# A change to a kernel

A Trainium2 kernel in raw Bass. Each change is traced through the code before it is run; then its result is given, and at the end why.

## The inputs

From the reference program:

~~~python
D_MODEL = 1024
BATCH = 1
SEQ = 2048
DEPTH = 1
CHUNK = 64
HEAD_DIM = 64
A_HEADS = 8
A_WIDTH = A_HEADS * HEAD_DIM
LEFT_CHUNKS = 8
BAND = (LEFT_CHUNKS + 1) * CHUNK
MAX_REL = 128
B_HEADS = 4
B_QK_DIM = HEAD_DIM
B_V_DIM = 2 * HEAD_DIM
B_WIDTH = B_HEADS * B_V_DIM
MIX_WIDTH = A_WIDTH + B_WIDTH
IN_WIDTH = 3 * A_WIDTH + 2 * (B_HEADS * 2 * B_QK_DIM) + B_WIDTH
ROPE_THETA = 500000.0
ROPE_DIM = B_QK_DIM // 4
Q_BLOCK = 128
N_EXPERTS = 32
TOP_K = 4
D_EXPERT = D_MODEL
SWIGLU_LIMIT = 7.0
SWIGLU_ALPHA = 1.702
EPS = 1e-6
NEG_INF = -1e30
N_MOD = 6
kernel_name = "hybrid_chunked_diffattn_moe_block"
_drawn_inputs = setup_inputs
def setup_inputs(seed: int = 0) -> dict:
    key = jax.random.key(seed)
    ks = jax.random.split(key, 24)
    f32 = jnp.float32
    nrm = lambda k, shp, sc: jax.random.normal(k, shp, f32) * sc
    x = nrm(ks[0], (BATCH, SEQ, D_MODEL), 1.0)
    c = nrm(ks[1], (BATCH, D_MODEL), 1.0)
    offset = jax.random.randint(ks[2], (BATCH, 1), 0, SEQ, dtype=jnp.int32)
    positions = (jnp.arange(SEQ, dtype=jnp.int32)[None, :] + offset).astype(jnp.int32)
    return {
        "x": x,
        "c": c,
        "positions": positions,
        "w_ada": nrm(ks[3], (DEPTH, D_MODEL, N_MOD * D_MODEL), 0.5 * D_MODEL ** -0.5),
        "b_ada": nrm(ks[4], (DEPTH, N_MOD * D_MODEL), 0.02),
        "g_mix_norm": 1.0 + nrm(ks[5], (DEPTH, D_MODEL), 0.02),
        "w_in": nrm(ks[6], (DEPTH, D_MODEL, IN_WIDTH), D_MODEL ** -0.5),
        "rel_bias": nrm(ks[7], (DEPTH, A_HEADS, 2 * MAX_REL + 1), 0.5),
        "lambda_q1": nrm(ks[8], (DEPTH, B_QK_DIM), 0.1),
        "lambda_k1": nrm(ks[9], (DEPTH, B_QK_DIM), 0.1),
        "lambda_q2": nrm(ks[10], (DEPTH, B_QK_DIM), 0.1),
        "lambda_k2": nrm(ks[11], (DEPTH, B_QK_DIM), 0.1),
        "g_subln": 1.0 + nrm(ks[12], (DEPTH, B_V_DIM), 0.02),
        "w_out": nrm(ks[13], (DEPTH, MIX_WIDTH, D_MODEL), MIX_WIDTH ** -0.5),
        "g_ffn_norm": 1.0 + nrm(ks[14], (DEPTH, D_MODEL), 0.02),
        "w_router": nrm(ks[15], (DEPTH, D_MODEL, N_EXPERTS), D_MODEL ** -0.5),
        "b_router": nrm(ks[16], (DEPTH, N_EXPERTS), 0.01),
        "w_gate_up": nrm(ks[17], (DEPTH, N_EXPERTS, D_MODEL, 2 * D_EXPERT), D_MODEL ** -0.5),
        "b_gate_up": nrm(ks[18], (DEPTH, N_EXPERTS, 2 * D_EXPERT), 0.02),
        "w_down": nrm(ks[19], (DEPTH, N_EXPERTS, D_EXPERT, D_MODEL), D_EXPERT ** -0.5),
        "b_down": nrm(ks[20], (DEPTH, N_EXPERTS, D_MODEL), 0.02),
        "g_final": 1.0 + nrm(ks[21], (D_MODEL,), 0.02),
    }
def setup_inputs(seed=0):
    import zlib
    import numpy as np
    out = dict(_drawn_inputs(seed))
    spreads = {}
    factors = {'g_mix_norm': 8.0,
     'rel_bias': 3.832,
     'lambda_q1': 4.527,
     'lambda_k1': 8.0,
     'lambda_q2': 200.0,
     'g_subln': 21.577,
     'g_ffn_norm': 3.436,
     'b_router': 4.693,
     'b_gate_up': 8.0,
     'b_down': 39.611,
     'g_final': 20.142,
     'lambda_k2': 3.482}
    for name, (base, spread) in spreads.items():
        noise = np.random.default_rng([zlib.crc32(name.encode()), seed]).standard_normal(out[name].shape)
        drawn = base * np.exp(spread * noise) if base else spread * noise
        out[name] = __import__('jax').numpy.asarray(drawn.astype(out[name].dtype))
    for name, factor in factors.items():
        out[name] = (out[name] * factor).astype(out[name].dtype)
    return out
~~~

## The kernel

This version passes the check below. Parts that the changes do not touch are left out, as marked.

~~~python
from contextlib import ExitStack
import numpy as np
import concourse.bass as bass
from concourse import mybir
P = 128
D = 1024
KT = D // P
SEQ = 2048
NT = SEQ // P
NG4 = SEQ // 512
NMOD = 6
HD = 64
# ... lines 13 to 18 left out
BAND_T = 5
BAND = BAND_T * P
MAX_REL = 128
RELW = 2 * MAX_REL + 1
# ... lines 23 to 30 stand in the diff
NEG = -1e30
LAM0 = 0.8 - 0.6
ROPE_HALF = 8
SCALE = HD ** -0.5
F32 = mybir.dt.float32
F32R = mybir.dt.float32r
I32 = mybir.dt.int32
# ... lines 38 to 41 left out
class Chain:
    def __init__(self, eng, sem, base=0):
        self.eng, self.sem, self.base, self.n = eng, sem, base, 0
# ... lines 45 to 48 left out
    def link(self, ins):
        self.add(ins)
        self.eng.wait_ge(self.sem, self.base + self.n)
def hold(eng, started, *waits):
    values = [(s, v if isinstance(v, int) else eng.to_reg(v)) for s, v in waits]
    eng.wait_ge(started, 1)
    for s, v in values:
        eng.wait_ge(s, v)
def build_program(nc, io):
    with ExitStack() as top:
        persistent = top
        def sb(ctx, name, shape, dt=F32):
            return ctx.enter_context(nc.sbuf_tensor(name, shape, dt))
        taken = []
        def sem(name):
            taken.append(nc.alloc_semaphore(name=name))
            return taken[-1]
        bank = [top.enter_context(nc.psum_tensor(f"bank{i}", [P, 512], F32)) for i in range(8)]
        ident = sb(persistent, "ident", [P, P])
        loaded = sem("constants_loaded")
        mod_d, o_d, acc_d, h2_d, list_d, toe_d = (
# ... lines 70 to 74 left out
        table = sb(persistent, "tile_table", [1, 128], I32)
# ... lines 76 to 86 left out
def stage1(nc, io, sb, sem, bank, ident, loaded, mod_d, toe_d, hT, cosT, sinT, rot):
    NCH = NMOD * D // 512
    with ExitStack() as ctx:
# ... lines 90 to 108 left out
        kh = sb(ctx, "kh", [P, SEQ])
# ... lines 110 to 126 left out
        xt_mm = sem("x_transposed")
# ... lines 128 to 133 left out
        pch = sem("stage1_pool_chain")
        toe_out = sem("toeplitz_stored")
        bias_out = sem("bias_tiles_stored")
        with nc.Block() as block:
            @block.sync
            def _(sp):
# ... lines 140 to 159 left out
            def _(pe):
                pe.wait_ge(c_rdy, 1)
                for n in range(NCH):
# ... lines 163 to 165 left out
                    for k in range(KT):
                        mm = pe.matmul(bank[n % 2][0:1, :], cact[:, k:k + 1], wada[:, n % 2, k, :],
                                       start=(k == 0), stop=(k == KT - 1))
                    mm.then_inc(m_mm, 1)
                    if n < 4:
                        pe.wait_ge(m_add, n + 1)
                        for j in range(4):
                            mm = pe.matmul(bank[2][:, 4 * n + j:4 * n + j + 1],
# ... lines 174 to 298 left out
def stage2(nc, io, sb, sem, bank, ident, o_d, toe_d, hT, cosT, sinT, rot):
    with ExitStack() as ctx:
# ... lines 301 to 308 left out
        PT = sb(ctx, "PT", [P, 4, 512])
# ... lines 310 to 321 left out
        go = sem("stage2_go")
        sconst = sem("stage2_constants")
        lamch, lam_dots, lam_exp = sem("lambda_chain"), sem("lambda_dots"), sem("lambda_exponentials")
        for group in ("A", "B"):
# ... lines 326 to 427 left out
            with nc.Block() as block:
# ... lines 429 to 548 left out
                def _(pool):
# ... lines 550 to 560 left out
                def _(dve):
# ... lines 562 to 574 left out
                    with dve.Fori(0, UNITS) as u:
                        ch = Chain(dve, s["dch"], u * PER)
                        for n in range(8):
                            cols = slice(n % 4 * 512, (n % 4 + 1) * 512)
                            raw, tmp = PT[:, n % 2, :], PT[:, 2 + n % 2, :]
# ... lines 580 to 591 left out
                        for step in range(NT + 1):
                            if step < NT:
# ... lines 594 to 598 left out
                                for c in range(2):
                                    for j, (kt, n) in enumerate(pieces):
# ... lines 601 to 608 left out
                                        cs = (kt - k0) * P
# ... lines 610 to 645 left out
def half(t):
# ... lines 647 to 650 left out
def stage3(nc, io, sb, sem, bank, ident, mod_d, o_d, acc_d, h2_d, list_d, table):
    with ExitStack() as ctx:
# ... lines 653 to 664 left out
        sq = sb(ctx, "sq3", [P, D])
# ... lines 666 to 672 left out
        iota = sb(ctx, "iota_e", [P, NE])
# ... lines 674 to 680 left out
        ex = sb(ctx, "ex", [P, 2, TOPK])
        es = sb(ctx, "es", [P, 2])
        oh = sb(ctx, "oh", [P, 2, TOPK, NE])
        M = sb(ctx, "M", [P, 2, NE])
        macc = sb(ctx, "macc", [P, NE])
        base = sb(ctx, "base", [P, 2, NE])
        ohs = sb(ctx, "ohs", [P, TOPK, NE])
# ... lines 688 to 696 stand in the diff
            "go", "constants_in", "weights_in", "oT_product", "oT_copied", "mix_product",
            "x1_ready", "squares_summed", "h2_ready", "h2T_product", "h2T_copied", "logits_product",
            "logits_copied", "exponentials", "max_negated", "onehots_ready", "ranks_product", "counts_added",
            "slots_ready", "pads_ready", "pool_chain", "prefilled",
# ... lines 701 to 703 left out
        o_in, x_in, acc_out, h2_out, scat = (
            [sem(f"s3_{n}{i}") for i in range(2)] for n in ("o_in", "x_in", "acc_stored", "h2_stored", "scattered"))
        NEARLY, NF, NM, NB = 7, 4, 5, 6
        with nc.Block() as block:
            @block.sync
            def _(sp):
                sp.dma_start(wout[:, :, :], io["w_out"].rearrange("(k p) n -> p k n", p=P)).then_inc(win, 16)
                for dst, src in ((gtm, mod_d[:, 2 * D:3 * D]), (sh2, mod_d[:, 3 * D:4 * D]),
                                 (g2s, mod_d[:, 4 * D:5 * D]), (g2, io["g_ffn_norm"])):
                    sp.dma_start(dst[:, :], src.broadcast_to([P, D])).then_inc(cin, 16)
                sp.dma_start(gsub[:, :], io["g_subln"].broadcast_to([P, P])).then_inc(cin, 16)
                sp.dma_start(br[:, :], io["b_router"].broadcast_to([P, NE])).then_inc(cin, 16)
                sp.dma_start(iota[:, :], io["iota_e"].broadcast_to([P, NE])).then_inc(cin, 16)
                sp.dma_start(eoff[:, :], io["expert_offset"].broadcast_to([P, NE])).then_inc(cin, 16)
                sp.dma_start(tri[:, :], io["tri"]).then_inc(cin, 16)
# ... lines 719 to 729 left out
            def _(pe):
                pe.wait_ge(cin, 176)
                pe.wait_ge(ini, 3)
                def step(t, b, early, front, middle, back):
                    if front:
                        pe.wait_ge(o_in[b], 16 * half(t - b) + 16)
                        pe.wait_ge(on_ok, B_HEADS * (t + 1))
                        for h in range(2):
                            wait(pe, oT_ev, 2 * t - 1 + h)
                            for j in range(4):
                                k = 4 * h + j
                                mm = pe.transpose(bank[h][:, j * P:(j + 1) * P], ot[:, b, k * P:(k + 1) * P],
# ... lines 742 to 745 left out
                        for h in range(2):
                            wait(pe, x1_ok, 2 * t - 1 + h)
                            for k in range(KT):
                                mm = pe.matmul(bank[2 + h][:, :], oT[:, b, k, :], wout[:, k, h * 512:(h + 1) * 512],
                                               start=(k == 0), stop=(k == KT - 1))
                            mm.then_inc(mix_mm, 1)
                    if middle:
                        c, tm = 1 - b, t - 1
                        pe.wait_ge(h2_ok, tm + 1)
                        for h in range(2):
                            wait(pe, hT_ev, 2 * tm - 1 + h)
                            for j in range(4):
                                k = 4 * h + j
                                mm = pe.transpose(bank[4 + h][:, j * P:(j + 1) * P], h2[:, c, k * P:(k + 1) * P],
# ... lines 760 to 763 left out
                        for k in range(KT):
                            mm = pe.matmul(bank[6][:, 0:NE], h2T[:, c, k, :], wr[:, k, :],
# ... lines 766 to 778 left out
            def _(act):
                def step(t, b, early, front, middle, back):
# ... lines 781 to 789 left out
                    if front:
                        act.wait_ge(x1_ok, 2 * t + 2)
                        wait(act, h2_ok, t)
                        act.activation(sq[:, :], xt[:, b, :], ACT.Square, accum_out=st[:, 0:1]).then_inc(sq_ok, 1)
                        act.wait_ge(ms_ok, t + 1)
                        act.activation(st[:, 2:3], st[:, 1:2], ACT.Sqrt).then_inc(rt_ok, 1)
                    if middle:
                        c, tm = 1 - b, t - 1
                        for h in range(2):
                            act.wait_ge(hT_mm, 2 * tm + 1 + h)
                            wait(act, lg_mm, tm - 1)
                            act.activation(h2T[:, c, 4 * h:4 * h + 4, :].rearrange("p a b -> p (a b)"),
                                           bank[4 + h][:, :], ACT.Copy).then_inc(hT_ev, 1)
                        act.wait_ge(nv_ok, tm + 1)
                        act.activation(ex[:, c, :], v8[:, c, 0:TOPK], ACT.Exp, bias=nv[:, c:c + 1],
                                       accum_out=es[:, c:c + 1]).then_inc(ex_ok, 1)
                pipelined(act, step)
            @block.gpsimd
            def _(pool):
# ... lines 809 to 822 stand in the diff
                        hold(pool, go, (x1_ok, 2 * t + 2))
                        pool.dma_start(acc_d[bass.ds(t * P, P), :], xt[:, b, :]).then_inc(acc_out[b], 16)
                        hold(pool, go, (h2_ok, t + 1))
                        pool.dma_start(h2_d[bass.ds(t * P, P), :], h2[:, b, :]).then_inc(h2_out[b], 16)
                    if back:
                        tb = t - 2
                        hold(pool, go, (slot_ok, tb + 1))
                        for k in range(TOPK):
# ... lines 831 to 834 left out
                for b in range(2):
                    pool.wait_ge(acc_out[b], 8 * NT)
                    pool.wait_ge(h2_out[b], 8 * NT)
                    pool.wait_ge(scat[b], 8 * NT * TOPK)
            @block.vector
            def _(dve):
                dve.wait_ge(cin, 176)
                dve.memset(ones[:, :], 1.0).then_inc(ini, 1)
                dve.memset(macc[:, :], 0.0).then_inc(ini, 1)
                dve.sem_inc(macc_ok, 1)
                dve.tensor_scalar(g2s[:, :], g2s[:, :], 1.0, None, ALU.add).then_inc(ini, 1)
                dve.wait_ge(ini, 3)
                dve.tensor_tensor(g2[:, :], g2[:, :], g2s[:, :], ALU.mult).then_inc(ini, 1)
                dve.tensor_scalar(gsub[:, :], gsub[:, :], 1.0 - LAM0, None, ALU.mult).then_inc(ini, 1)
                dve.wait_ge(ini, 5)
                dve.wait_ge(pref, 48)
                def step(t, b, early, front, middle, back):
                    if early:
                        ch = Chain(dve, che1, (t + 1) * NEARLY)
                        c = 1 - b
                        dve.wait_ge(o_in[c], 16 * half(t + 1 - c) + 16)
                        heads = ot[:, c, AW:D].rearrange("p (h d) -> p h d", h=B_HEADS)
                        ch.link(dve.tensor_scalar(osq[:, 0, :, :], heads, -2.0 ** 100, 2.0 ** 100, ALU.max, ALU.min))
                        ch.link(dve.scalar_tensor_tensor(osq[:, 1, :, :], osq[:, 0, :, :], 2.0 ** -80,
                                                         osq[:, 0, :, :], ALU.mult, ALU.mult))
                        ch.link(dve.tensor_reduce(hs[:, 0, :], osq[:, 1, :, :], AX, ALU.add))
                        ch.link(dve.tensor_scalar(hs[:, 3, :], hs[:, 0, :], 2.0 ** 48, 2.0 ** -40, ALU.is_le, ALU.mult))
# ... lines 862 to 866 left out
                        for h in range(B_HEADS):
                            dve.scalar_tensor_tensor(heads[:, h, :], heads[:, h, :], hs[:, 4, h:h + 1], gsub[:, :],
                                                     ALU.mult, ALU.mult).then_inc(on_ok, 1)
                        assert ch.n == NEARLY
                    if front:
                        ch = Chain(dve, chf, t * NF)
                        dve.wait_ge(x_in[b], 16 * half(t - b) + 16)
                        for h in range(2):
                            cs = slice(h * 512, (h + 1) * 512)
# ... lines 876 to 908 left out
                    if back:
                        tb = t - 2
                        ch = Chain(dve, chb, tb * NB)
                        wait(dve, scat[b], 16 * TOPK * half(tb - b))
# ... lines 913 to 915 left out
                        ch.link(dve.tensor_tensor(base[:, b, :], bank[7][:, 0:NE], eoff[:, :], ALU.add))
                        ch.link(dve.tensor_scalar(tokc[:, :], tokc[:, :], float(P), None, ALU.add))
                        dve.tensor_tensor(macc[:, :], macc[:, :], M[:, b, :], ALU.add).then_inc(macc_ok, 1)
                        for k in range(TOPK):
                            ch.link(dve.tensor_tensor_reduce(ohs[:, k, :], oh[:, b, k, :], base[:, b, :], 1.0, 0.0,
                                                             ALU.mult, ALU.add, slotf[:, b, k:k + 1]))
                        dve.tensor_copy(slot[:, b, :], slotf[:, b, :]).then_inc(slot_ok, 1)
                        assert ch.n == NB
# ... lines 924 to 1142 stand in the diff
    with ExitStack() as ctx:
        xf = sb(ctx, "xf", [P, R, D])
        yf = sb(ctx, "yf", [P, R, D])
        sq = sb(ctx, "sq5", [P, D])
# ... lines 1147 to 1151 left out
        cin, ss_ok, f_ok, vch, ms_ok, rt_ok = (sem(f"s5_{n}") for n in (
            "gain_in", "squares_summed", "result_ready", "vector_chain", "mean_square", "root"))
        x_in, f_out = ([sem(f"s5_{n}{i}") for i in range(R)] for n in ("rows_in", "result_stored"))
        with nc.Block() as block:
            @block.sync
            def _(sp):
                sp.dma_start(gf[:, :], io["g_final"].broadcast_to([P, D])).then_inc(cin, 16)
                with sp.Fori(0, NT // R) as i:
                    for j in range(R):
                        sp.wait_ge(f_ok, R * i)
                        sp.dma_start(xf[:, j, :], acc_d[bass.ds((i * R + j) * P, P), :]).then_inc(x_in[j], 16)
            @block.scalar
            def _(act):
# ... lines 1165 to 1172 left out
            def _(dve):
# ... lines 1174 to 1186 left out
            def _(pool):
# ... lines 1188 to 1194 left out
def shape_constants():
# ... lines 1196 to 1198 left out
    for base in (0, HD):
        for f in range(ROPE_HALF):
            lo, hi = base + f, base + ROPE_HALF + f
# ... lines 1202 to 1211 left out
def kernel(**inputs):
# ... lines 1213 to 1215 left out
    arrays = {
        "x": g["x"][0],
        "c_col": np.ascontiguousarray(g["c"].reshape(KT, P).T),
        "g_mix_col": np.ascontiguousarray(g["g_mix_norm"].reshape(KT, P).T),
        "positions": g["positions"],
        "w_ada": g["w_ada"][0], "b_ada": g["b_ada"],
        "w_in": g["w_in"][0],
        "rel_rev": np.ascontiguousarray(g["rel_bias"][0, :, ::-1]),
        "lambdas": np.concatenate([g["lambda_q1"], g["lambda_k1"], g["lambda_q2"], g["lambda_k2"]]),
        "g_subln": g["g_subln"],
# ... lines 1226 to 1232 stand in the diff
    }
    nc = _bacc.Bacc("TRN2", target_bir_lowering=False, num_devices=1)
    io = {n: nc.dram_tensor(f"in_{n}", a.shape, mybir.dt.from_np(a.dtype), kind="ExternalInput").ap()
          for n, a in arrays.items()}
    for n, shape in (("mod_scratch", (1, NMOD * D)), ("o_scratch", (SEQ, D)), ("acc_scratch", (ROWS, D)),
                     ("h2_scratch", (ROWS, D)), ("list_scratch", (NE * CAP, 2)), ("toe_scratch", (A_HEADS, TOE)),
                     ("bias_scratch", (A_HEADS, P, TOE))):
        io[n] = nc.dram_tensor(n, shape, F32, kind="Internal").ap()
    io["out"] = nc.dram_tensor("out_0", (SEQ, D), F32, kind="ExternalOutput").ap()
# ... lines 1242 to 1244 left out
~~~

## The check

Each version is built for the chip and then run in the instruction-level simulator with its race detector on. The run must end, and the outputs must be finite and agree with the reference within bounds. A version can fail by a data race, a semaphore race, a deadlock, NaN or inf, wrong values, a read of memory that it has not written, or a refusal by the build. The simulator fills memory that was never written with NaN and refuses most reads of bytes that still belong to an earlier tile.

## Change 1, to the kernel above

~~~diff
--- before.py
+++ after.py
@@ -23,8 +23,10 @@
 TOE = BAND + P - 1
 NE = 32
 TOPK = 4
-CAP = SEQ
-ROWS = SEQ + P
+TOK = 320
+CAP = -(-SEQ // TOK) * TOK + TOK
+PADS = CAP * NE // P
+ROWS = SEQ + PADS
 ALPHA = 1.702
 LIMIT = 7.0
 EPS = 1e-6
@@ -688,9 +690,8 @@
         slotf = sb(ctx, "slotf", [P, 2, TOPK])
         slot = sb(ctx, "slot", [P, 2, TOPK], I32)
         pay = sb(ctx, "pay", [P, 2, TOPK, 2])
-        padl = sb(ctx, "padl", [P, CAP * NE // P, 2])
+        padl = sb(ctx, "padl", [P, PADS, 2])
         cnt = sb(ctx, "cnt", [P, 4, NE])
-        cnti = sb(ctx, "cnti", [P, NE], I32)
         (go, cin, win, oT_mm, oT_ev, mix_mm, x1_ok, sq_ok, h2_ok, hT_mm, hT_ev, lg_mm, lg_ok,
          ex_ok, nv_ok, oh_ok, rk_mm, macc_ok, slot_ok, pads, pch, pref, ini, chf, chm,
          chb, che, cmm, tab_ok, on_ok, ms_ok, rt_ok, oms_ok, ort_ok, che1) = (sem(f"s3_{n}") for n in (
@@ -809,14 +810,14 @@
                 ch = Chain(pool, pch)
                 padi = padl[:, :, :].bitcast(I32)
                 ch.link(pool.memset(padl[:, :, :], 0.0))
-                pool.iota(padi[:, :, 0].rearrange("p (a b) -> p a b", b=P), [[0, CAP * NE // P // P], [1, P]],
-                          base=SEQ, channel_multiplier=0).then_inc(pads, 1)
+                pool.iota(padi[:, :, 0], [[1, PADS]], base=SEQ, channel_multiplier=0).then_inc(pads, 1)
                 ch.link(pool.memset(sq[:, :], 0.0))
-                pool.dma_start(acc_d[SEQ:ROWS, :], sq[:, :]).then_inc(pref, 16)
-                pool.dma_start(h2_d[SEQ:ROWS, :], sq[:, :]).then_inc(pref, 16)
+                for dst in (acc_d, h2_d):
+                    for i in range(PADS // P):
+                        pool.dma_start(dst[SEQ + i * P:SEQ + (i + 1) * P, :], sq[:, :]).then_inc(pref, 16)
                 pool.wait_ge(pads, 1)
                 pool.dma_start(list_d.rearrange("(p a) b -> p a b", p=P), padl[:, :, :]).then_inc(pref, 16)
-                pool.wait_ge(pref, 48)
+                pool.wait_ge(pref, 16 * (1 + 2 * PADS // P))
                 pool.sem_inc(go, 1)
                 def step(t, b, early, front, middle, back):
                     if front:
@@ -924,219 +925,299 @@
                 pipelined(dve, step)
                 ch = Chain(dve, che)
                 dve.wait_ge(cmm, 1)
-                ch.link(dve.tensor_scalar(cnt[:, 0, :], bank[7][:, 0:NE], float(P - 1), None, ALU.add))
-                ch.link(dve.tensor_copy(cnti[:, :], cnt[:, 0, :]))
-                ch.link(dve.tensor_scalar(cnti[:, :], cnti[:, :], 7, None, ALU.arith_shift_right))
-                ch.link(dve.tensor_copy(cnt[:, 1, :], cnti[:, :]))
-                ch.link(dve.tensor_scalar(cnt[:, 1, :], cnt[:, 1, :], 1.0, None, ALU.max))
+                ch.link(dve.tensor_copy(cnt[:, 0, :], bank[7][:, 0:NE]))
+                ch.link(dve.memset(cnt[:, 1, :], 1.0))
+                for j in range(1, CAP // TOK):
+                    ch.link(dve.scalar_tensor_tensor(cnt[:, 1, :], cnt[:, 0, :], float(j * TOK), cnt[:, 1, :],
+                                                     ALU.is_gt, ALU.add))
                 ch.link(dve.tensor_tensor_scan(cnt[:, 2, :], ones[:, 0:NE], cnt[:, 1, :], 0.0, ALU.mult, ALU.add))
                 ch.link(dve.tensor_tensor(cnt[:, 3, :], cnt[:, 2, :], cnt[:, 1, :], ALU.subtract))
                 ch.link(dve.tensor_copy(table[0:1, 0:NE], cnt[0:1, 1, :]))
                 ch.link(dve.tensor_copy(table[0:1, NE:2 * NE], cnt[0:1, 3, :]))
                 ch.link(dve.tensor_copy(table[0:1, 2 * NE:2 * NE + 1], cnt[0:1, 2, NE - 1:NE]))
 def stage4(nc, io, sb, sem, bank, ident, mod_d, acc_d, h2_d, list_d, table):
+    RAW, SPL = 3, 3
+    UPT, PPT = 12, 6
+    MT = D // P
+    subs = [(s, min(P, TOK - s * P)) for s in range(-(-TOK // P))]
+    NS = len(subs)
+    NX = 2 * NS
     with ExitStack() as ctx:
-        wgu = sb(ctx, "wgu", [P, 2, KT, 2 * D])
-        wd = sb(ctx, "wd", [P, KT, D])
-        bgu = sb(ctx, "bgu", [P, 2 * D])
+        raw = sb(ctx, "raw", [P, RAW, 2, KT, 256])
+        hi = [sb(ctx, f"w_hi{i}", [P, 2048], F32R) for i in range(SPL)]
+        lo = [sb(ctx, f"w_lo{i}", [P, 2048], F32R) for i in range(SPL)]
+        xg = sb(ctx, "xg", [P, NS, D])
+        x_hi = sb(ctx, "x_hi", [P, KT, TOK], F32R)
+        x_lo = sb(ctx, "x_lo", [P, KT, TOK], F32R)
+        a_hi = sb(ctx, "a_hi", [P, MT, TOK], F32R)
+        a_lo = sb(ctx, "a_lo", [P, MT, TOK], F32R)
+        a = sb(ctx, "a", [P, 2, TOK])
+        gate = sb(ctx, "gate", [P, TOK])
+        sig = sb(ctx, "sig", [P, TOK])
+        up = sb(ctx, "up", [P, TOK])
+        bgu = sb(ctx, "bgu", [P, NE * 2 * MT])
+        bcur = sb(ctx, "bcur", [P, 2 * MT])
         bd = sb(ctx, "bd", [P, D])
         gtf = sb(ctx, "gtf", [P, D])
-        xg = sb(ctx, "xg", [P, D])
-        xT = sb(ctx, "xT", [P, KT, P])
-        gate = sb(ctx, "gate", [P, 512])
-        sig = sb(ctx, "sig", [P, 512])
-        up = sb(ctx, "up", [P, 512])
-        a = sb(ctx, "a", [P, D])
-        aT = sb(ctx, "aT", [P, KT, P])
-        y = sb(ctx, "y", [P, D])
-        idn = sb(ctx, "idn", [P, 2])
-        idc = sb(ctx, "idc", [P, 2])
+        y = sb(ctx, "y", [P, NS, D])
+        idn = sb(ctx, "idn", [P, NS, 2])
+        idc = sb(ctx, "idc", [P, NS, 2])
         pidx = sb(ctx, "pidx", [P, 1])
-        (go, cin, wd_in, bg_in, bd_in, gu_mm, g_ev, tx_mm, tx_ev, a_ok, ta_mm, ta_ev, y_mm, y_ok,
-         li, xg_in, sc, idc_ok, sig_ok, gate_ok, gch, pch, tab) = (sem(f"s4_{n}") for n in (
-            "go", "constants_in", "down_in", "bias_gu_in", "bias_d_in", "gate_up_product",
-            "gate_up_read", "x_transposed", "xT_copied", "act_ready", "act_transposed", "aT_copied",
-            "down_product", "y_ready", "list_in", "rows_gathered", "scattered", "ids_current",
-            "sigmoid_ready", "gate_ready", "vector_chain", "pool_chain", "tab"))
-        gu_in = [sem(f"s4_gate_up_in{i}") for i in range(2)]
-        NG = 6
+        (go, cin, bd_in, gu_mm, g_ev, tx_mm, xhi_ok, xlo_ok, a_ok, ahi_ok, alo_ok, dn_mm, yb_ok, y_ok,
+         hi_ok, lo_ok, li, xg_in, sc, idc_ok, sig_ok, gch, bc_ok, pch,
+         cleared) = (sem(f"s4_{n}") for n in (
+            "go", "constants_in", "bias_down_in", "gate_up_product", "gate_up_read", "x_transposed",
+            "x_high", "x_low", "act_ready", "act_high", "act_low", "down_product", "down_read", "y_ready",
+            "weights_high", "weights_low", "list_in", "rows_gathered", "scattered", "ids_current",
+            "sigmoid_ready", "vector_chain", "bias_current", "pool_chain", "rows_cleared"))
+        raw_in = [sem(f"s4_raw_in{i}") for i in range(RAW)]
+        NG = 2 * MT
+        LO0 = 2 * RAW
         def expert_tiles(eng, e):
-            n = eng.value_load(table[0:1, bass.ds(e, 1)], min_val=1, max_val=CAP // P)
-            b = eng.value_load(table[0:1, bass.ds(e + NE, 1)], min_val=0, max_val=TOPK * NT + NE)
+            n = eng.value_load(table[0:1, bass.ds(e, 1)], min_val=1, max_val=CAP // TOK)
+            b = eng.value_load(table[0:1, bass.ds(e + NE, 1)], min_val=0, max_val=TOPK * SEQ // TOK + NE)
             return n, b
+        def over_tiles(eng, tile):
+            with eng.Fori(0, NE) as e:
+                n, before = expert_tiles(eng, e)
+                with eng.Fori(0, n) as r:
+                    tile(e, r, before + r)
+        def total_tiles(eng):
+            return eng.value_load(table[0:1, 2 * NE:2 * NE + 1], min_val=NE, max_val=TOPK * SEQ // TOK + NE)
+        def split_views(u):
+            slot, half_ = (u // 2) % RAW, u % 2
+            h, l = hi[u % SPL], lo[u % SPL]
+            if u < MT:
+                src = raw[:, slot, :, :, half_ * P:(half_ + 1) * P].rearrange("p o k n -> p (o k) n")
+                return src, h[:, :].rearrange("p (a n) -> p a n", n=P), l[:, :].rearrange("p (a n) -> p a n", n=P)
+            src = raw[:, slot, half_, :, :].rearrange("p k n -> p (k n)")
+            return src, h[:, :], l[:, :]
+        def raw_arrived(eng, u, g):
+            p = u // 2
+            eng.wait_ge(raw_in[p % RAW], 32 * (2 * g + p // RAW) + 32)
         with nc.Block() as block:
             @block.sync
             def _(sp):
+                def load_pair(e, p, g):
+                    sp.wait_ge(lo_ok, UPT * g + 2 * p + 2)
+                    slot = p % RAW
+                    if p < 4:
+                        for o in range(2):
+                            c0 = o * D + p * 256
+                            sp.dma_start(raw[:, slot, o, :, :], io["w_gate_up"][bass.ds(e, 1), :, c0:c0 + 256]
+                                         .rearrange("o (k p) n -> p (o k) n", p=P)).then_inc(raw_in[slot], 16)
+                    else:
+                        for kh in range(2):
+                            sp.dma_start(raw[:, slot, kh, :, :].rearrange("p k n -> p (k n)")
+                                         .rearrange("p (k n) -> p k n", n=512),
+                                         io["w_down"][bass.ds(e, 1), kh * 512:(kh + 1) * 512,
+                                                      (p - 4) * 512:(p - 3) * 512]
+                                         .rearrange("o (k p) n -> p (o k) n", p=P)).then_inc(raw_in[slot], 16)
+                def tile(e, r, g):
+                    for p in range(PPT):
+                        load_pair(e, p, g)
+                        if p == 0:
+                            sp.wait_ge(y_ok, NX * g)
+                            sp.dma_start(bd[:, :], io["b_down"][bass.ds(e, 1), :].broadcast_to([P, D])).then_inc(bd_in, 16)
+                sp.dma_start(bgu[:, :], io["b_gate_up_col"]).then_inc(cin, 16)
                 sp.dma_start(gtf[:, :], mod_d[:, 5 * D:6 * D].broadcast_to([P, D])).then_inc(cin, 16)
                 sp.dma_start(pidx[:, :], io["partition_index"]).then_inc(cin, 16)
-                def load_gu(e, b):
-                    sp.dma_start(wgu[:, b, :, :], io["w_gate_up"][bass.ds(e, 1), :, :]
-                                 .rearrange("o (k p) n -> p (o k) n", p=P)).then_inc(gu_in[b], 16)
-                def load_down(e):
-                    before = sp.value_load(table[0:1, bass.ds(e + NE, 1)], min_val=0, max_val=TOPK * NT + NE)
-                    sp.wait_ge(g_ev, 4 * before)
-                    sp.dma_start(bgu[:, :], io["b_gate_up"][bass.ds(e, 1), :].broadcast_to([P, 2 * D])).then_inc(bg_in, 16)
-                    sp.wait_ge(y_mm, 2 * before)
-                    sp.dma_start(wd[:, :, :], io["w_down"][bass.ds(e, 1), :, :]
-                                 .rearrange("o (k p) n -> p (o k) n", p=P)).then_inc(wd_in, 16)
-                    sp.wait_ge(y_ok, 2 * before)
-                    sp.dma_start(bd[:, :], io["b_down"][bass.ds(e, 1), :].broadcast_to([P, D])).then_inc(bd_in, 16)
-                load_gu(0, 0)
-                with sp.Fori(0, NE // 2 - 1) as i:
-                    for b in range(2):
-                        load_down(2 * i + b)
-                        load_gu(2 * i + b + 1, 1 - b)
-                load_down(NE - 2)
-                load_gu(NE - 1, 1)
-                load_down(NE - 1)
+                over_tiles(sp, tile)
+                total = total_tiles(sp)
+                for p in range(2):
+                    load_pair(NE - 1, p, total)
             @block.tensor
             def _(pe):
-                def transpose_x(g, h, slot):
-                    pe.wait_ge(xg_in, 16 * g + 16)
-                    for j in range(4):
-                        k = 4 * h + j
-                        mm = pe.transpose(bank[slot][:, j * P:(j + 1) * P], xg[:, k * P:(k + 1) * P], ident[:, :])
+                def transpose_x(g, j):
+                    s, h = j // 2, j % 2
+                    if not (isinstance(g, int) and j == 0):
+                        pe.wait_ge(xlo_ok, NX * g + j)
+                    for i in range(4):
+                        k = 4 * h + i
+                        mm = pe.transpose(bank[7][:, i * P:(i + 1) * P], xg[:, s, k * P:(k + 1) * P], ident[:, :])
                     mm.then_inc(tx_mm, 1)
-                def transpose_a(g, h, slot):
-                    pe.wait_ge(a_ok, 2 * g + h + 1)
-                    for j in range(4):
-                        k = 4 * h + j
-                        mm = pe.transpose(bank[slot][:, j * P:(j + 1) * P], a[:, k * P:(k + 1) * P], ident[:, :])
-                    mm.then_inc(ta_mm, 1)
-                def down(g, half, c, first, last):
-                    for j in range(4):
-                        k = 4 * half + j
-                        mm = pe.matmul(bank[4 + c][:, :], aT[:, k, :], wd[:, k, c * 512:(c + 1) * 512],
-                                       start=first and j == 0, stop=last and j == 3)
-                    if last:
-                        mm.then_inc(y_mm, 1)
-                def tile(i, b, g):
-                    e = 2 * i + b
-                    pe.wait_ge(gu_in[b], 16 * i + 16)
-                    pe.wait_ge(tx_ev, 2 * g + 2)
-                    for q in range(4):
-                        h, u = q // 2, q % 2
-                        if q == 0:
-                            pe.wait_ge(g_ev, 4 * g)
-                        c0 = u * D + h * 512
-                        for k in range(KT):
-                            mm = pe.matmul(bank[q][:, :], xT[:, k, :], wgu[:, b, k, c0:c0 + 512],
-                                           start=(k == 0), stop=(k == KT - 1))
-                        mm.then_inc(gu_mm, 1)
-                    transpose_a(g, 0, 6)
-                    transpose_x(g + 1, 0, 7)
-                    pe.wait_ge(wd_in, 16 * e + 16)
-                    pe.wait_ge(ta_ev, 2 * g + 1)
-                    pe.wait_ge(y_ok, 2 * g)
-                    down(g, 0, 0, True, False)
-                    transpose_x(g + 1, 1, 6)
-                    pe.wait_ge(tx_ev, 2 * g + 3)
-                    transpose_a(g, 1, 7)
-                    down(g, 0, 1, True, False)
-                    pe.wait_ge(ta_ev, 2 * g + 2)
-                    down(g, 1, 0, False, True)
-                    down(g, 1, 1, False, True)
-                transpose_x(0, 0, 7)
-                transpose_x(0, 1, 6)
-                with pe.Fori(0, NE // 2) as i:
-                    for b in range(2):
-                        n, before = expert_tiles(pe, 2 * i + b)
-                        with pe.Fori(0, n) as r:
-                            tile(i, b, before + r)
+                def tile(e, r, g):
+                    pe.wait_ge(xlo_ok, NX * g + NX)
+                    for m in range(MT):
+                        pe.wait_ge(lo_ok, UPT * g + m + 1 + LO0)
+                        if m >= 2:
+                            pe.wait_ge(g_ev, 2 * MT * g + 2 * (m - 2) + 2)
+                        for o in range(2):
+                            out = bank[2 * (m % 2) + o][:, 0:TOK]
+                            for k in range(KT):
+                                at = slice((o * KT + k) * P, (o * KT + k + 1) * P)
+                                pe.matmul(out, hi[m % SPL][:, at], x_hi[:, k, :], start=(k == 0), stop=False)
+                                pe.matmul(out, hi[m % SPL][:, at], x_lo[:, k, :], start=False, stop=False)
+                                mm = pe.matmul(out, lo[m % SPL][:, at], x_hi[:, k, :], start=False,
+                                               stop=(k == KT - 1))
+                            mm.then_inc(gu_mm, 1)
+                    pe.wait_ge(xg_in, 16 * NS * g + 32 * NS)
+                    for c in range(2):
+                        for kh in range(2):
+                            d = 2 * c + kh
+                            u = MT + d
+                            pe.wait_ge(lo_ok, UPT * g + u + 1 + LO0)
+                            if c == 0:
+                                pe.wait_ge(alo_ok, MT * g + 4 * kh + 4)
+                            for s, rows in subs:
+                                if d == 2:
+                                    pe.wait_ge(yb_ok, NX * g + s + 1)
+                                tk = slice(s * P, s * P + rows)
+                                out = bank[4 + s][0:rows, :]
+                                for i in range(4):
+                                    k, at = 4 * kh + i, slice(i * 512, (i + 1) * 512)
+                                    pe.matmul(out, a_hi[:, k, tk], hi[u % SPL][:, at], start=(kh == 0 and i == 0),
+                                              stop=False)
+                                    pe.matmul(out, a_hi[:, k, tk], lo[u % SPL][:, at], start=False, stop=False)
+                                    mm = pe.matmul(out, a_lo[:, k, tk], hi[u % SPL][:, at], start=False,
+                                                   stop=(kh == 1 and i == 3))
+                                mm.then_inc(dn_mm, 1)
+                                if c == 0:
+                                    transpose_x(g + 1, NS * kh + s)
+                pe.wait_ge(xg_in, 16 * NS)
+                for j in range(NX):
+                    transpose_x(0, j)
+                over_tiles(pe, tile)
             @block.scalar
             def _(act):
-                def copy_x(g, h, slot):
-                    act.wait_ge(tx_mm, 2 * g + 1 + h)
-                    act.activation(xT[:, 4 * h:4 * h + 4, :].rearrange("p a b -> p (a b)"), bank[slot][:, :],
-                                   ACT.Copy).then_inc(tx_ev, 1)
-                def copy_a(g, h, slot):
-                    act.wait_ge(ta_mm, 2 * g + 1 + h)
-                    act.activation(aT[:, 4 * h:4 * h + 4, :].rearrange("p a b -> p (a b)"), bank[slot][:, :],
-                                   ACT.Copy).then_inc(ta_ev, 1)
-                def tile(g):
-                    for h in range(2):
-                        act.wait_ge(gate_ok, 2 * g + h + 1)
+                def split_hi(u, g):
+                    raw_arrived(act, u, g)
+                    src, h, _ = split_views(u)
+                    act.activation(h, src, ACT.Copy).then_inc(hi_ok, 1)
+                def split_next(u, g):
+                    if u < MT:
+                        act.wait_ge(gu_mm, 2 * MT * g + 2 * u + 2)
+                    else:
+                        act.wait_ge(dn_mm, 4 * NS * g + NS * (u - MT + 1))
+                    split_hi((u + SPL) % UPT, g + (u + SPL) // UPT)
+                def x_high(g, j):
+                    (s, rows), h = subs[j // 2], j % 2
+                    act.wait_ge(tx_mm, NX * g + j + 1)
+                    act.activation(x_hi[:, 4 * h:4 * h + 4, s * P:s * P + rows],
+                                   bank[7][:, :].rearrange("p (k n) -> p k n", n=P)[:, :, 0:rows],
+                                   ACT.Copy).then_inc(xhi_ok, 1)
+                def tile(e, r, g):
+                    for m in range(MT):
+                        act.wait_ge(g_ev, 2 * MT * g + 2 * m + 1)
                         act.activation(sig[:, :], gate[:, :], ACT.Sigmoid, scale=ALPHA).then_inc(sig_ok, 1)
-                    copy_a(g, 0, 6)
-                    copy_x(g + 1, 0, 7)
-                    copy_x(g + 1, 1, 6)
-                    copy_a(g, 1, 7)
-                copy_x(0, 0, 7)
-                copy_x(0, 1, 6)
-                with act.Fori(0, NE) as e:
-                    n, before = expert_tiles(act, e)
-                    with act.Fori(0, n) as r:
-                        tile(before + r)
+                        split_next(m, g)
+                        act.wait_ge(a_ok, MT * g + m + 1)
+                        act.activation(a_hi[:, m, :], a[:, m % 2, :], ACT.Copy).then_inc(ahi_ok, 1)
+                    for d in range(4):
+                        if d < 2:
+                            for s in range(NS):
+                                x_high(g + 1, NS * d + s)
+                        split_next(MT + d, g)
+                for u in range(SPL):
+                    split_hi(u, 0)
+                for j in range(NX):
+                    x_high(0, j)
+                over_tiles(act, tile)
             @block.vector
             def _(dve):
-                def tile(e, g):
+                def split_lo(u, g):
+                    dve.wait_ge(hi_ok, UPT * g + u + 1)
+                    src, h, l = split_views(u)
+                    dve.tensor_tensor(l, src, h, ALU.subtract).then_inc(lo_ok, 1)
+                def split_next(u, g):
+                    split_lo((u + SPL) % UPT, g + (u + SPL) // UPT)
+                def x_low(g, j):
+                    (s, rows), h = subs[j // 2], j % 2
+                    dve.wait_ge(xhi_ok, NX * g + j + 1)
+                    dst = (slice(None), slice(4 * h, 4 * h + 4), slice(s * P, s * P + rows))
+                    dve.tensor_tensor(x_lo[dst], bank[7][:, :].rearrange("p (k n) -> p k n", n=P)[:, :, 0:rows],
+                                      x_hi[dst], ALU.subtract).then_inc(xlo_ok, 1)
+                def act_low(g, m):
+                    dve.wait_ge(ahi_ok, MT * g + m + 1)
+                    dve.tensor_tensor(a_lo[:, m, :], a[:, m % 2, :], a_hi[:, m, :],
+                                      ALU.subtract).then_inc(alo_ok, 1)
+                def result(g, c, s, rows):
+                    cs = slice(c * 512, (c + 1) * 512)
+                    dve.wait_ge(dn_mm, 4 * NS * g + 2 * NS * c + NS + s + 1)
+                    dve.tensor_tensor(y[0:rows, s, cs], bank[4 + s][0:rows, :], bd[0:rows, cs],
+                                      ALU.add).then_inc(yb_ok, 1)
+                    dve.wait_ge(yb_ok, NX * g + NS * c + s + 1)
+                    dve.scalar_tensor_tensor(y[0:rows, s, cs], y[0:rows, s, cs], idc[0:rows, s, 1:2],
+                                             gtf[0:rows, cs], ALU.mult, ALU.mult).then_inc(y_ok, 1)
+                def tile(e, r, g):
                     ch = Chain(dve, gch, g * NG)
-                    dve.wait_ge(bg_in, 16 * e + 16)
-                    for h in range(2):
-                        cs = slice(h * 512, (h + 1) * 512)
-                        dve.wait_ge(gu_mm, 4 * g + 2 * h + 1)
-                        dve.tensor_tensor(gate[:, :], bank[2 * h][:, :], bgu[:, cs], ALU.add).then_inc(g_ev, 1)
-                        dve.wait_ge(g_ev, 4 * g + 2 * h + 1)
-                        dve.tensor_scalar(gate[:, :], gate[:, :], LIMIT, None, ALU.min).then_inc(gate_ok, 1)
-                        dve.wait_ge(gu_mm, 4 * g + 2 * h + 2)
-                        dve.tensor_tensor(up[:, :], bank[2 * h + 1][:, :], bgu[:, D + h * 512:D + (h + 1) * 512],
-                                          ALU.add).then_inc(g_ev, 1)
-                        dve.wait_ge(g_ev, 4 * g + 2 * h + 2)
-                        ch.link(dve.tensor_scalar(up[:, :], up[:, :], -LIMIT, LIMIT, ALU.max, ALU.min))
-                        dve.wait_ge(sig_ok, 2 * g + h + 1)
+                    dve.tensor_copy(bcur[:, :], bgu[:, bass.ds(e * 2 * MT, 2 * MT)]).then_inc(bc_ok, 1)
+                    dve.wait_ge(bc_ok, g + 1)
+                    for m in range(MT):
+                        dve.wait_ge(gu_mm, 2 * MT * g + 2 * m + 1)
+                        dve.tensor_scalar(gate[:, :], bank[2 * (m % 2)][:, 0:TOK], bcur[:, m:m + 1], LIMIT, ALU.add,
+                                          ALU.min).then_inc(g_ev, 1)
+                        dve.wait_ge(gu_mm, 2 * MT * g + 2 * m + 2)
+                        dve.tensor_scalar(up[:, :], bank[2 * (m % 2) + 1][:, 0:TOK], bcur[:, MT + m:MT + m + 1], -LIMIT,
+                                          ALU.add, ALU.max).then_inc(g_ev, 1)
+                        dve.wait_ge(g_ev, 2 * MT * g + 2 * m + 2)
+                        ch.link(dve.tensor_scalar(up[:, :], up[:, :], LIMIT, 1.0, ALU.min, ALU.add))
+                        if m:
+                            act_low(g, m - 1)
+                        split_next(m, g)
+                        dve.wait_ge(sig_ok, MT * g + m + 1)
                         ch.link(dve.tensor_tensor(gate[:, :], gate[:, :], sig[:, :], ALU.mult))
-                        dve.wait_ge(ta_mm, 2 * g + h)
-                        dve.scalar_tensor_tensor(a[:, cs], up[:, :], 1.0, gate[:, :], ALU.add,
-                                                 ALU.mult).then_inc(a_ok, 1)
-                        dve.wait_ge(a_ok, 2 * g + h + 1)
-                    dve.wait_ge(bd_in, 16 * e + 16)
-                    dve.wait_ge(idc_ok, g + 1)
-                    dve.wait_ge(sc, 16 * g + 16)
-                    for c in range(2):
-                        cs = slice(c * 512, (c + 1) * 512)
-                        dve.wait_ge(y_mm, 2 * g + c + 1)
-                        ch.link(dve.tensor_tensor(y[:, cs], bank[4 + c][:, :], bd[:, cs], ALU.add))
-                        dve.scalar_tensor_tensor(y[:, cs], y[:, cs], idc[:, 1:2], gtf[:, cs], ALU.mult,
-                                                 ALU.mult).then_inc(y_ok, 1)
+                        dve.tensor_tensor(a[:, m % 2, :], up[:, :], gate[:, :], ALU.mult).then_inc(a_ok, 1)
+                        dve.wait_ge(a_ok, MT * g + m + 1)
+                    act_low(g, MT - 1)
+                    dve.wait_ge(bd_in, 16 * g + 16)
+                    dve.wait_ge(idc_ok, NS * g + NS)
+                    dve.wait_ge(sc, 16 * NS * g + 16 * NS)
+                    for d in range(4):
+                        for s, rows in subs:
+                            if d % 2 == 1:
+                                result(g, d // 2, s, rows)
+                            if d < 2:
+                                x_low(g + 1, NS * d + s)
+                        split_next(MT + d, g)
                     assert ch.n == NG
-                dve.wait_ge(cin, 32)
-                dve.memset(y[:, :], 0.0).then_inc(go, 1)
-                with dve.Fori(0, NE) as e:
-                    n, before = expert_tiles(dve, e)
-                    with dve.Fori(0, n) as r:
-                        tile(e, before + r)
+                dve.sem_inc(lo_ok, LO0)
+                dve.wait_ge(cin, 48)
+                dve.memset(xg[:, :, :], 0.0).then_inc(cleared, 1)
+                dve.wait_ge(cleared, 1)
+                dve.memset(y[:, :, :], 0.0).then_inc(go, 1)
+                for u in range(SPL):
+                    split_lo(u, 0)
+                for j in range(NX):
+                    x_low(0, j)
+                over_tiles(dve, tile)
             @block.gpsimd
             def _(pool):
-                pool.wait_ge(cin, 32)
-                pool.memset(idc[:, :], 0.0).then_inc(pch, 1)
+                pool.wait_ge(cin, 48)
+                pool.memset(idc[:, :, :], 0.0).then_inc(pch, 1)
                 pool.wait_ge(pch, 1)
-                pool.tensor_scalar(idc[:, 0:1].bitcast(I32), pidx[:, 0:1], float(SEQ), None, ALU.add).then_inc(pch, 1)
-                hold(pool, go, (pch, 2))
+                for s in range(NS):
+                    pool.tensor_scalar(idc[:, s, 0:1].bitcast(I32), pidx[:, 0:1], float(SEQ + s * P), None,
+                                       ALU.add).then_inc(pch, 1)
+                hold(pool, go, (pch, 1 + NS))
                 def scatter():
-                    pool.indirect_dma_start(acc_d, bass.IndirectOffsetOnAxis(ap=idc[:, 0:1].bitcast(I32), axis=0),
-                                            y[:, :], None, compute_op=ALU.add).then_inc(sc, 16)
+                    for s, rows in subs:
+                        pool.indirect_dma_start(
+                            acc_d, bass.IndirectOffsetOnAxis(ap=idc[0:rows, s, 0:1].bitcast(I32), axis=0),
+                            y[0:rows, s, :], None, compute_op=ALU.add).then_inc(sc, 16)
                 def gather():
-                    pool.indirect_dma_start(xg[:, :], None, h2_d, bass.IndirectOffsetOnAxis(
-                        ap=idn[:, 0:1].bitcast(I32), axis=0)).then_inc(xg_in, 16)
+                    for s, rows in subs:
+                        pool.indirect_dma_start(xg[0:rows, s, :], None, h2_d, bass.IndirectOffsetOnAxis(
+                            ap=idn[0:rows, s, 0:1].bitcast(I32), axis=0)).then_inc(xg_in, 16)
                 def tile(e, r, g):
-                    pool.dma_start(idn[:, :], list_d[bass.ds(e * CAP + r * P, P), :]).then_inc(li, 16)
-                    hold(pool, go, (li, 16 * g + 16), (tx_mm, 2 * g))
+                    for s, rows in subs:
+                        pool.dma_start(idn[0:rows, s, :],
+                                       list_d[bass.ds(e * CAP + r * TOK + s * P, rows), :]).then_inc(li, 16)
+                    hold(pool, go, (li, 16 * NS * g + 16 * NS), (tx_mm, NX * g))
                     gather()
-                    hold(pool, go, (y_ok, 2 * g))
+                    hold(pool, go, (y_ok, NX * g))
                     scatter()
-                    hold(pool, go, (sc, 16 * g + 16), (xg_in, 16 * g + 16))
-                    pool.tensor_copy(idc[:, :], idn[:, :]).then_inc(idc_ok, 1)
-                    hold(pool, go, (idc_ok, g + 1))
-                with pool.Fori(0, NE) as e:
-                    n, before = expert_tiles(pool, e)
-                    with pool.Fori(0, n) as r:
-                        tile(e, r, before + r)
-                total = pool.value_load(table[0:1, 2 * NE:2 * NE + 1], min_val=NE, max_val=TOPK * NT + NE)
-                hold(pool, go, (tx_mm, 2 * total))
+                    hold(pool, go, (sc, 16 * NS * g + 16 * NS), (xg_in, 16 * NS * g + 16 * NS))
+                    for s, rows in subs:
+                        pool.tensor_copy(idc[0:rows, s, :], idn[0:rows, s, :]).then_inc(idc_ok, 1)
+                    hold(pool, go, (idc_ok, NS * g + NS))
+                over_tiles(pool, tile)
+                total = total_tiles(pool)
+                hold(pool, go, (tx_mm, NX * total))
                 gather()
-                hold(pool, go, (y_ok, 2 * total))
+                hold(pool, go, (y_ok, NX * total))
                 scatter()
-                hold(pool, go, (sc, 16 * total + 16), (xg_in, 16 * total + 16))
+                hold(pool, go, (sc, 16 * NS * total + 16 * NS), (xg_in, 16 * NS * total + 16 * NS))
                 pool.sem_inc(go, 1)
 def stage5(nc, io, sb, sem, acc_d):
     R = 4
@@ -1226,7 +1307,8 @@
         "w_out": g["w_out"][0],
         "g_ffn_norm": g["g_ffn_norm"],
         "w_router": g["w_router"][0], "b_router": g["b_router"],
-        "w_gate_up": g["w_gate_up"][0], "b_gate_up": g["b_gate_up"][0],
+        "w_gate_up": g["w_gate_up"][0],
+        "b_gate_up_col": np.ascontiguousarray(g["b_gate_up"][0].reshape(NE * 2 * D // P, P).T),
         "w_down": g["w_down"][0], "b_down": g["b_down"][0],
         "g_final": g["g_final"][None, :],
         **shape_constants(),
~~~

### Trace

1. Inventory of the diff.
   - Constants: `TOK = 320`, `CAP` 2560, `PADS` 640, `ROWS` 2688.
   - Stage 3 tiles: `padl` becomes [P, 640, 2]; `cnti` goes.
   - Stage 3 Pool prologue: one flat iota, ten prefill DMAs out of `sq`, and a Pool wait on `pref` of 16 * (1 + 2 * 640 // 128) = 176.
   - Stage 3 counts: `cnt[:, 1]` now comes from comparisons.
   - Stage 4: rewritten with 320-row tiles, high/low F32R splits, banks 0-3 for gate/up, 4-6 for down, 7 for x transposes, and new semaphores.
   - Host: `b_gate_up_col` replaces `b_gate_up`.

2. Sizes. ceil(2048/320) = 7, so CAP = 7*320 + 320 = 2560, and PADS = 2560*32/128 = 640. `list_d` holds 81920 rows = 128*640, which fits `"(p a) b -> p a b"`. Pad ids run from 2048 to 2687, below ROWS = 2688. Is an id repeated inside one indirect DMA? A sub-tile spans at most 128 consecutive list rows, and the pad ids have period 640, so they differ. The initial `idc` ids stop at 2048+256+127 = 2431. Both ranges are in bounds.

3. Stage 4 SBUF per partition. `raw` takes 49152; hi and lo 49152; `xg` 12288; x_hi/x_lo 20480; a_hi/a_lo 20480; `a` 2560; gate/sig/up 3840; `bgu` 2048; bd and gtf 8192; `y` 12288; and about 150 more. That is about 180.6 kB. The old set was about 207 kB, led by `wgu` at 131072, so the new set is smaller. In stage 3 `padl` grows by 1024 bytes and `cnti` returns 128; the rest of that total is left out.

4. Counts. `for j in range(1, CAP // TOK)` runs j = 1..7 and adds one whenever the count exceeds 320j. A count of 0 gives 1; 320 gives 1; 321 gives 2; 2048 gives 7. The bound `max_val=8` holds, and the sum is at most 25+32 = 57. `dve.memset(cnt[:, 1, :], 1.0)` is linked before its first read. The operands are one SBUF pair with immediates, and the only PSUM read is the `tensor_copy` from bank 7.

5. Stage 3 prologue. Each of the ten DMAs does `.then_inc(pref, 16)` and reads `sq`; the list DMA adds 16 more, so eleven DMAs total 176. Pool waits for 176. Who else waits on `pref`? The Vector prologue, outside the diff, still says `dve.wait_ge(pref, 48)`. Before the change three DMAs gave exactly 48, so that wait meant all had landed. Now 48 is an intermediate value among eleven increments.

6. Can different increments meet that wait? Pool issues the first ten DMAs with no wait between them; `pool.wait_ge(pads, 1)` concerns the iota only, and the eleventh DMA follows. The Trainium skill's DMA page says that completion is not ordered by issue, that the semaphore counts each engine's +1 separately, and that with several DMAs in flight on one semaphore a lower threshold can be filled by a later DMA's early completions. So 48 may be made of any mixture of the increments. Nothing holds Pool back from issuing the fourth and later DMAs until the Vector wait has passed. The wait is therefore not tied to particular increments.

7. What does the wait protect? Scalar at t = 0 does `act.wait_ge(x1_ok, 2 * t + 2)` and then `act.activation(sq[:, :], xt[:, b, :], ACT.Square, ...)`, which overwrites `sq`. The printed route to `x1_ok` goes through Vector, which passes `pref` at 48. The other seven or more prefill DMAs may still read `sq`. Pool's full wait releases `go`, and the printed stage 3 waits on `go` are Pool's own holds. Lines 719-729 and 781-789 are left out, so a further order cannot be excluded from view; none is printed. If it is absent, this is also a data race on `sq`, with nonzero pad rows possible. The ambiguous wait of step 6 stands either way.

8. Stage 4 weight ring. `dve.sem_inc(lo_ok, LO0)` adds 6. SP for pair p waits `UPT * g + 2 * p + 2`: p = 0..2 at g = 0 needs at most 6, so the three slots fill. p = 3 needs 8, which is two real splits, exactly the units of pair 0 in the same slot. For p = 5 the wait is 12, or six splits, which is pair 2. PE's `UPT * g + u + 1 + LO0` counts u+1 real splits. Does ACT overwrite `hi[m % 3]` while it is in use? It waits `gu_mm` at 16g+2m+2, after PE's reads of unit m. At the end the splits need units 0-2 of tile `total`, and `for p in range(2)` loads pairs 0 and 1.

9. Stage 4 x path. Gather 0 gives `xg_in` 48, and PE transposes six pieces into bank 7. Piece j waits `xlo_ok` at NX*g+j, so the previous piece was read first. PE in tile g waits `16 * NS * g + 32 * NS`, which is gather g+1. Pool issues that gather after `tx_mm` reaches 6(g+1) and before it holds on `y_ok`, so there is no cycle. Rows 64-127 of `xg[:, 2]` are zeroed under `cleared` before `go`, so the full transpose reads written bytes. At the last trip Pool regathers with the old `idn`, still valid ids.

10. Down path. At g = 0, d = 2, PE waits `yb_ok` at s+1. DVE produces that in d = 1 from `dn_mm` at 3+s+1, already incremented, and `bd_in` at 16 needs only `y_ok` 0. DVE writes `y` after `sc` 48g+48, the scatter of the preceding result. The `bd` reload waits `y_ok` at 6g. Banks 0-3 in the next tile are protected because PE passed `alo_ok` at 8g+8, which follows the last bank reads by DVE.

11. Activation path. `gate` and `sig` are not reused before `a_ok`. `a[:, m % 2]` is rewritten two trips later, after `act_low` waited `ahi_ok`. There are two links per m over eight m, 16 = NG. The stationary and moving operands in each product are both F32R, and 320 and 512 columns fit a bank. No refusal shows here.

12. Weighing. Stage 4's new handshakes close on the printed lines. The stale `dve.wait_ge(pref, 48)` does not: eleven DMAs now feed a semaphore on which an engine waits for three. That wait comes in stage 3's Vector prologue, before the first `sq` overwrite, so the ambiguous wait should be met first, with the `sq` data race next. The forecast is that the race detector reports a semaphore race on `pref`; the main alternative is that it reports the access to `sq`.

Verdict before the run: it fails with a semaphore race (chance of passing: 9 in 100).

### Result

The version failed with a semaphore race.

~~~text
SemaphoreRace: DVE (I-7513) waits for semaphore $121 s3_prefilled >= 48, which can be met by Pool (I-7326) (incremented it to 16), Pool (I-7327) (incremented it to 32), Pool (I-7328) (incremented it to 48) and also by Pool (I-7334) (incremented it to 144), Pool (I-7335) (incremented it to 160), Pool (I-7337) (incremented it to 176): on hardware the wait may pass after either.
~~~

## Trying a fix

Step 5 found this fault, and step 6 its mechanism. DVE (I-7513) is `dve.wait_ge(pref, 48)` on `s3_prefilled`; the Pool instructions listed, up to 176, are increments of the eleven prefill DMAs. The Vector wait must count all eleven, as Pool's does; that also orders the `sq` overwrite of step 7.

~~~diff
--- before.py
+++ after.py
@@ -849,5 +849,5 @@
                 dve.tensor_scalar(gsub[:, :], gsub[:, :], 1.0 - LAM0, None, ALU.mult).then_inc(ini, 1)
                 dve.wait_ge(ini, 5)
-                dve.wait_ge(pref, 48)
+                dve.wait_ge(pref, 16 * (1 + 2 * PADS // P))
                 def step(t, b, early, front, middle, back):
                     if early:
~~~

The count becomes 16 * (1 + 10) = 176, the whole sum of the prefill increments, so no uncounted increment remains and `sq` is written only after its DMAs have read it. Pool issues all eleven without needing Vector, so no cycle arises. The patch takes no space. The remaining risk is a fault in the rewritten stage 4 that this stop hid: three accumulating scatters in flight together, the F32R splits, or a value error. The printed handshakes close, so a pass is more likely. Chance of passing: 77 in 100.

The patched version passed the check.

The patch cures the reported race: Vector now waits for the full 176, and the whole check passes; the patched version was not run on a chip. It gives up the overlap of Vector's steps with the later prefill DMAs. The cause's "that also orders the `sq` overwrite of step 7", and the forecast's like claim, rest on left-out lines, since no printed line increments `x1_ok`; that order is likely.

## Why change 1 failed

The rule, from the message and the Trainium skill's DMA page: completion is not in issue order, and with several DMAs in flight on one semaphore a partial threshold does not say which data landed. Before the change the same line was protected by having only three DMAs, so 48 was the full total.

On a chip the wait may really pass early, and Scalar may then overwrite `sq` while DMAs read it, unless left-out lines order it. Harm to the output is unclear: only pad rows are written, list weights come from `memset(padl[:, :, :], 0.0)`, and stage 5 reads just the first SEQ rows.

The trace in hindsight. Steps 5 and 6 decided it, and they hold. Step 7 calls the route to `x1_ok` printed, but no printed line increments `x1_ok`.

The second fault of step 7, the overwrite of `sq`, is likely in the failing version, but rested on left-out lines and the message does not name it. In the patched version, if `x1_ok` does come through Vector, those DMAs have finished before the overwrite. The passing run supports steps 2 to 4 and 8 to 11 in the simulator only.

To carry over. When a change adds DMAs that increment an existing semaphore, find every engine that waits on it, including those outside the diff, and check each threshold again. A threshold below the new total is still sound if each increment that it leaves out is ordered after the wait, or after the increments that it counts; here neither held, so the threshold had to be the new total.
